# A change to a kernel

A Trainium2 kernel in raw Bass. Each change is traced through the code before it is run; then its result is given, and at the end why.

## The inputs

From the reference program:

~~~python
D_MODEL = 1024
BATCH = 1
SEQ = 1024
DEPTH = 1
D_MIX = D_MODEL
D_POOL = D_MIX // 2
POOL_WINDOWS = (2, 4, 8, 16)
N_POOL_GROUPS = len(POOL_WINDOWS)
POOL_GROUP = D_POOL // N_POOL_GROUPS
HEAD_DIM = 64
D_ATTN = D_MIX - D_POOL
N_HEADS = D_ATTN // HEAD_DIM
N_KV_HEADS = 2
GQA_GROUP = N_HEADS // N_KV_HEADS
D_KV = N_KV_HEADS * HEAD_DIM
WINDOW = 128
BLOCK = 128
IN_WIDTHS = (D_POOL, D_POOL, D_ATTN, D_KV, D_KV, D_ATTN)
D_IN = sum(IN_WIDTHS)
EPS = 1e-6
NEG_INF = -1e30
CHUNK = 64
Q_BLOCK = 128
H_FOX = 8
H_CHK = 8
W_FOX = H_FOX * HEAD_DIM
W_CHK = H_CHK * HEAD_DIM
LEFT_CHUNKS = 8
MAX_REL = 128
N_REL = 2 * MAX_REL + 1
N_BRANCH = 2
D_FF = 4 * D_MODEL
NEG = -1e30
N_IN = 3 * W_FOX + H_FOX + 3 * W_CHK + N_BRANCH * D_MODEL
SPLITS = tuple(np.cumsum([W_FOX, W_FOX, W_FOX, H_FOX, W_CHK, W_CHK, W_CHK]).tolist())
_drawn_inputs = setup_inputs
def setup_inputs(seed=0):
    out = dict(first_inputs(seed))
    for name, value in second_inputs(seed + 1).items():
        if name != "x":
            out[name + "_2"] = value
    return out
def setup_inputs(seed=0):
    import zlib
    import numpy as np
    out = dict(_drawn_inputs(seed))
    spreads = {}
    factors = {'attn_sinks': 5.432,
     'norm1_2': 8.0,
     'rel_bias_2': 3.264,
     'norm2_2': 3.597,
     'final_norm_2': 2.673}
    for name, (base, spread) in spreads.items():
        noise = np.random.default_rng([zlib.crc32(name.encode()), seed]).standard_normal(out[name].shape)
        drawn = base * np.exp(spread * noise) if base else spread * noise
        out[name] = __import__('jax').numpy.asarray(drawn.astype(out[name].dtype))
    for name, factor in factors.items():
        out[name] = (out[name] * factor).astype(out[name].dtype)
    return out
~~~

## The kernel

This version passes the check below. Parts that the changes do not touch are left out, as marked.

~~~python
from contextlib import ExitStack
import concourse.bass as bass
from concourse import mybir
ALU = mybir.AluOpType
ACT = mybir.ActivationFunctionType
F32 = mybir.dt.float32
F32R = mybir.dt.float32r
BF16 = mybir.dt.bfloat16
P = 128
S = 1024
D = 1024
NB = S // P
KT = D // P
HALF = 512
HD = 64
NH = 8
EPS = 1e-6
BIG = 1e30
# ... lines 19 to 22 left out
G_POOL = 0
G_K1, G_V1 = 6, 7
# ... lines 25 to 36 stand in the diff
CONSTS_MADE = 14
SWA, CHK, FOX = 0, 1, 2
KEY_BLOCKS = {SWA: 2, FOX: 8, CHK: 5}
PAIRS = 4
# ... lines 41 to 51 left out
            ends.append(n)
    return ends
# ... lines 54 to 61 stand in the diff
    return TWO if r in (0, 2 * PAIRS - 1) else THREE
def keys_of(kind, qb):
    n = min(qb + 1, KEY_BLOCKS[kind])
    return qb + 1 - n, n
def units_of(kind):
    out, first = [], 0
# ... lines 68 to 86 left out
        self.eng, self.sem, self.at, self.n = eng, sem, 0, 0
# ... lines 88 to 99 left out
def build(nc, x, w_in, pool_w, pool_scale, attn_sinks, w_out, norm_pre, norm_post, norm1_2, w_in_2,
# ... lines 101 to 105 left out
    x1_store = nc.dram_tensor("x1_store", (P, KT, S), F32, kind="Internal").ap()
    base = (nc.sbuf_base + 31) // 32 * 32
    KB = 1024
    used = {"top": base}
    def place(name, shape, dtype, offset):
        return nc.alloc_sbuf_tensor_at(name, shape, dtype, offset=offset)
# ... lines 112 to 118 left out
    raw = keep("raw", [P, 2, 4, P], F32)
    w_base = used["top"]
    w_hi = keep("w_hi", [P, 2, 4, P], F32R)
    w_lo = keep("w_lo", [P, 2, 4, P], F32R)
    h_hi = keep("h_hi", [P, KT, S], F32R)
    h_lo = keep("h_lo", [P, KT, S], F32R)
    rstd = keep("rstd", [P, S], F32)
    ident = keep("ident", [P, P], F32)
    ones = keep("ones", [P, P], F32R)
    rms = keep("rms", [P, 4, NB], F32)
    mean_w = keep("mean_w", [P, 1], F32)
    ident_b = keep("ident_b", [P, P], BF16)
    causal_b = keep("causal_b", [P, P], BF16)
    gains = keep("gains", [P, 5, KT], F32)
# ... lines 133 to 143 left out
    y_hi = keep("y_hi", [P, NB], F32R)
    eps_col = keep("eps_col", [P, 1], F32)
    X0 = w_base + (used["top"] - w_base + HALF - 1) // HALF * HALF
    X = place("X", [P, KT, S], F32, X0)
    O0 = X0 + 32 * KB
    O = place("O", [P, KT, S], F32, O0)
    T0 = O0 + 32 * KB
    def t_at(name, shape, dtype, kib):
        return place(name, shape, dtype, T0 + int(kib * KB))
    sq = t_at("sq", [P, 2, S], F32, 40)
    sumsq = t_at("sumsq", [P, S], F32, 48)
    diag = [t_at("diag_hi", [P, S], F32R, 40), t_at("diag_lo", [P, S], F32R, 44)]
# ... lines 156 to 177 left out
    z_swa = t_at("z_swa", [P, S], F32, 50.25)
    dist = t_at("dist", [P, 256], F32, 32)
    outside = t_at("outside", [P, 256], F32, 33)
    BUF = {SWA: dict(q=[q_st[0], q_swa1], kh=[k_hi[0]] * 2, kl=[k_lo[0]] * 2, v=[v_seq[0]] * 2,
# ... lines 182 to 189 stand in the diff
    o_lo = place("o_lo", [P, KT, S], F32R, O0)
    g_z = t_at("g_z", [P, 2, S], F32, 4)
    merge = t_at("merge", [P, KT, S], F32, 12)
    g_m = t_at("g_m", [P, 2, S], F32, 44)
    relu = t_at("relu", [P, 2, S], F32, 32)
    hid = t_at("hid", [P, 2, S], F32, 40)
    u_hi = t_at("u_hi", [P, KT, S], F32R, 0)
    u_lo = place("u_lo", [P, KT, S], F32R, O0)
    y_out = t_at("y_out", [P, 4, D], F32, 0)
    x_in = place("x_in", [P, NB, D], F32, O0)
    def f32(ap):
        return ap.bitcast(F32)
    with ExitStack() as ctx:
        ps = ctx.enter_context(nc.psum_tensor("ps", [P, 8, HALF], F32))
        def pair(n):
            return ps[:, 2 * n:2 * n + 2, :].rearrange("p b n -> p (b n)")
        def bank(n, cols=HALF):
            return ps[:, n, 0:cols]
        def sem(name):
            return ctx.enter_context(nc.semaphore(name))
# ... lines 210 to 212 left out
        raw_loaded = [sem("raw_loaded0"), sem("raw_loaded1")]
        consts_made = sem("consts_made")
        pool_made = sem("pool_made")
        hi_made = sem("hi_made")
        weights_split = sem("weights_split")
        halves_done = sem("halves_done")
        pairs_free = sem("pairs_free")
# ... lines 220 to 222 left out
        operand_hi = sem("operand_hi")
        operand_ready = sem("operand_ready")
        squared = sem("squared")
        summed = sem("summed")
        mean_done = sem("mean_done")
        root_made = sem("root_made")
        diag_made = sem("diag_made")
        spread_done = sem("spread_done")
        rstd_ready = sem("rstd_ready")
        pooled_ready = sem("pooled_ready")
# ... lines 233 to 235 left out
        act_steps = sem("act_steps")
        gated = sem("gated")
# ... lines 238 to 243 stand in the diff
        v_ready = sem("v_ready")
        scored = sem("scored")
# ... lines 246 to 250 left out
        pv_done = sem("pv_done")
        o_scaled = sem("o_scaled")
# ... lines 253 to 259 stand in the diff
        f_scaled = sem("f_scaled")
        f_exp = sem("f_exp")
# ... lines 262 to 279 left out
        w_in2_v = w_in_2.rearrange("(k p) n -> p k n", p=P)
        w_out_v = w_out.rearrange("(k p) n -> p k n", p=P)
# ... lines 282 to 287 left out
        def _(sp):
            def load(before, slot, src):
                if before is not None:
                    sp.wait_ge(weights_split, before - 1)
                    sp.sem_inc(slots_begun)
                sp.dma_start(raw[:, slot], src).then_inc(raw_loaded[slot], 16)
            def chunk(g, w, col, w_second=None, first=False):
                if not isinstance(col, int):
                    col = sp.snap(col)
                for half in range(2):
                    if w_second is None:
                        src = w[:, 4 * half:4 * half + 4, bass.ds(col, P)]
                    else:
                        src = (w, w_second)[half][:, :, bass.ds(col, P)]
                    load(None if first else 2 * g + half, half, src)
            for i in range(2):
                sp.dma_start(x_in[:, i], x[0, i * P:(i + 1) * P, :]).then_inc(x_loaded[i], 16)
            for i in range(2, NB):
                if i == 5:
                    chunk(0, w_in_v, C_POOL, first=True)
                sp.dma_start(x_in[:, i], x[0, i * P:(i + 1) * P, :]).then_inc(x_loaded[i], 16)
# ... lines 309 to 314 left out
            with sp.Fori(0, PAIRS) as j:
                chunk(G_SWA + 2 * j, w_in_v, C_Q + j * P)
# ... lines 317 to 329 stand in the diff
                        chunk(g0 + 3 * j + n, w_in2_v, cols[n] + j * P)
            with sp.Fori(0, 8) as i:
                chunk(G_GATES2 + 3 * i, w_in2_v, C_GA + i * P)
                chunk(G_GATES2 + 3 * i + 1, w_in2_v, C_GB + i * P)
# ... lines 334 to 347 left out
        def _(pool):
# ... lines 349 to 368 left out
                               base=-1, pattern=[[1, 256]], channel_multiplier=-1).then_inc(consts_made, 1)
            for h in range(NH):
# ... lines 371 to 401 stand in the diff
                half, kk = k // 4, k % 4
                if order is None:
                    order, slot = 2 * g + half, half
                else:
                    slot = order % 2
                if k == 0:
                    pe.wait_ge(pairs_free, g + 3 - dist_)
                if kk == 0:
                    pe.wait_ge(weights_split, order + 1)
                if ready is not None:
                    pe.wait_ge(ready[0], ready[1] + k)
                dst = to if split is None or half == 0 else split
                first = k == 0 or (split is not None and kk == 0)
                last = k == KT - 1 or (split is not None and kk == 3)
                w1, w2 = w_hi[:, slot, kk], w_lo[:, slot, kk]
                for n in range(2):
                    c = slice(n * HALF, (n + 1) * HALF)
                    o = bank(2 * dst + n)
                    pe.matmul(o, w1, hi[:, k, c], start=first, stop=False)
                    pe.matmul(o, w1, lo[:, k, c], start=False, stop=False)
                    mm = pe.matmul(o, w2, hi[:, k, c], start=False, stop=last)
                if kk == 3:
                    mm.then_inc(halves_done, 1)
            def chunk(g, to, dist_=2, **operand):
# ... lines 426 to 445 stand in the diff
                for b in range(NB):
                    mm = pe.transpose(ps[:, 6 + b // 4, (b % 4) * P:(b % 4 + 1) * P],
                                      tmp[:, b * P:(b + 1) * P], ident[:])
                mm.then_inc(v_turned, 1)
            def turn_heads(pair_no, qb):
                pe.wait_ge(o_scaled, 1 + 16 * pair_no + 2 * qb + 2)
                pe.wait_ge(heads_stored, 1 + pair_no * NB + qb)
                pe.transpose(bank(3, P), o_seq[:, qb % 2], ident[:]).then_inc(heads_turned, 1)
            def attention(kind, pair_no, group0, st, kv=None, g_v=None, v_no=None, g_next=None, fill=NONE,
# ... lines 455 to 458 left out
                def scores(n):
# ... lines 460 to 463 left out
                    if kind == SWA:
                        pe.wait_ge(masked, max(1, u0 + n))
                        cols = slice(k0 * P, (k0 + nk) * P)
# ... lines 467 to 573 left out
                attention(SWA, j, GROUPS[SWA] * j, j % 2, kv=j // 2, g_next=G_SWA + 2 * (j + 1),
                          fill=SWA_Q if j + 1 < PAIRS else SWA_POOL)
# ... lines 576 to 603 stand in the diff
                pe.wait_ge(staged, 5 + 2 * (r + 1))
                attention(kind, PAIRS + r, GROUP0[kind] + GROUPS[kind] * (r % PAIRS), r % 2,
                          g_v=G_HEADS2 + 3 * r + 2, v_no=r + 2, g_next=G_HEADS2 + 3 * (r + 1) + (r == 0),
                          fill=fill_of(r), ahead=r == 0)
            for k in range(KT):
                k_step(G_GATES2 + 2, k, 2, 3, hi=o_hi, lo=o_lo, ready=(branch_ready, 1), split=3)
                if k == 0:
                    turn_heads(3 * PAIRS - 1, NB - 1)
            with pe.Fori(1, 8) as i:
                g = G_GATES2 + 3 * i
                chunk(g, 0, dist_=2)
# ... lines 615 to 631 stand in the diff
                    up(i, 1)
                with pe.Fori(0, 4) as i:
                    chunk(G_MLP + 16 * c + 8 + 2 * i, 0, ready=(hidden_ready, KT * c + 1))
                    chunk(G_MLP + 16 * c + 9 + 2 * i, 1)
            def turn_result(i, ks):
                for k in ks:
                    mm = pe.transpose(ps[:, 2 * Y_PAIR[i % 4] + k // 4, (k % 4) * P:(k % 4 + 1) * P],
                                      X[:, k, i * P:(i + 1) * P], ident[:])
                if ks[-1] == KT - 1:
                    mm.then_inc(y_turned, 1)
            pe.wait_ge(x_gained, KT - 1)
            turn_result(0, range(KT - 1))
            pe.wait_ge(pairs_free, G_END + 2)
            for i in (1, 2):
                turn_result(i, range(KT - 1))
# ... lines 647 to 653 stand in the diff
                else:
                    pe.wait_ge(y_made[i % 2], (i - 4) // 2 + 1)
                turn_result(i, range(KT))
        @block.scalar
        def _(act):
            mine = Count(act, act_steps)
            def load(dst, src):
                act.dma_start(dst, src, allow_slow_non_contiguous=True).then_inc(consts_loaded, 16)
# ... lines 662 to 671 left out
            def operand_hi_k(k, src, gain, hi=h_hi):
                scale = 1.0 if gain is None else gains[:, gain, k:k + 1]
                act.activation(hi[:, k], src[:, k], ACT.Copy, scale=scale).then_inc(operand_hi, 1)
            def square(n, k, src):
                if KT * n + k >= 2:
                    act.wait_ge(summed, KT * n + k - 1)
# ... lines 678 to 685 stand in the diff
                    act.wait_ge(*readers)
                act.activation(rstd[:], pair(3), ACT.Copy).then_inc(rstd_ready, 1)
            def round_q(g, q, hh):
                act.wait_ge(pairs_free, g + 3)
                a = slice(0, HD) if hh == 0 else slice(HD, P)
                act.activation(q[a, hh], tmp[a], ACT.Copy, scale=-(HD ** -0.5)).then_inc(staged_hi, 1)
            def round_k(g, k, part):
                act.wait_ge(pairs_free, g + 3)
# ... lines 694 to 747 left out
            def pool_gate(g, g_chunk):
                act.wait_ge(pairs_free, g_chunk + 3)
                act.wait_ge(cat_ready, g)
# ... lines 751 to 756 left out
            def pair_constants(j):
                act.activation(pair_c[:, j % 2, 0:2], sinks[:, 2 * j:2 * j + 2], ACT.Copy, scale=-1.0)
                act.activation(pair_c[:, j % 2, 2:4], slopes[:, 2 * j:2 * j + 2],
                               ACT.Copy).then_inc(pair_consts, 1)
# ... lines 761 to 774 stand in the diff
            for j in range(PAIRS):
                def events(n):
                    if n == 0:
# ... lines 778 to 784 stand in the diff
                    if 1 <= n - ENDS[SWA_Q][0] <= 2:
# ... lines 786 to 804 stand in the diff
                    if kind == FOX:
                        act.dma_start(bias_fox[st][hh][:], c_rows[2 * j + hh:2 * j + hh + 1, :].broadcast_to([P, S])
# ... lines 807 to 876 left out
            act.wait_ge(halves_done, 2 * (G_OUT2 - 1))
# ... lines 878 to 880 left out
            act.wait_ge(halves_done, 2 * G_OUT2)
            for k in range(KT):
                act.dma_start(X[:, k], x1_store[:, k]).then_inc(x1_loaded[k], 16)
# ... lines 884 to 891 stand in the diff
                        g = G_MLP + 16 * c + 2 * i + b
                        act.wait_ge(pairs_free, g + 3)
                        mine.done(act.activation(hid[:, b], relu[:, b], ACT.Square))
                        mine.wait()
                        act.wait_ge(halves_done, 2 * (G_MLP + 16 * c))
                        act.activation(h_hi[:, bass.ds(2 * i + b, 1)].rearrange("p a n -> p (a n)"),
                                       hid[:, b], ACT.Copy).then_inc(hid_hi, 1)
# ... lines 899 to 907 stand in the diff
                if i >= 4:
                    act.wait_ge(out_stored[i % 4], 16)
                act.activation(y_out[:, i % 4], pair(Y_PAIR[i % 4]), ACT.Copy,
                               scale=rms[:, 2, i:i + 1]).then_inc(y_made[1], 1)
        @block.vector
        def _(dve):
            mine = Count(dve, own)
            def operand_lo(s, k, src, gain, hi=h_hi, lo=h_lo):
                dve.wait_ge(operand_hi, KT * s + k + 1)
                if gain is None:
                    ins = dve.tensor_tensor(lo[:, k], src[:, k], f32(hi[:, k]), ALU.subtract)
                else:
                    ins = dve.scalar_tensor_tensor(out=lo[:, k], in0=src[:, k], scalar=gains[:, gain, k:k + 1],
                                                   in1=f32(hi[:, k]), op0=ALU.mult, op1=ALU.subtract)
                ins.then_inc(operand_ready, 1)
            def add_square(n, k):
# ... lines 924 to 939 stand in the diff
                    mine.done(ins)
                step(dve.reciprocal(y, root))
# ... lines 942 to 959 stand in the diff
            def leave(g, to, dst, norm):
                dve.wait_ge(halves_done, 2 * g + 2)
                dve.wait_ge(rstd_ready, max(norm, 1))
                dve.tensor_tensor(dst, pair(to), rstd[:], ALU.mult).then_inc(pairs_free, 1)
                dve.wait_ge(pairs_free, g + 3)
            def rest_q(hi, q, hh):
                dve.wait_ge(staged_hi, hi + hh + 1)
                a, b = (slice(0, HD), slice(HD, P)) if hh == 0 else (slice(HD, P), slice(0, HD))
                ins = dve.scalar_tensor_tensor(out=q[b, hh], in0=tmp[a], scalar=-(HD ** -0.5),
# ... lines 969 to 971 left out
            def rest_k(hi, k, lo, part):
# ... lines 973 to 976 left out
                ins = dve.tensor_tensor(lo[dst, hh], tmp[a], f32(k[a, hh]), ALU.subtract)
# ... lines 978 to 1133 left out
                dve.wait_ge(bias_masked, j + 1)
                attention(SWA, j, GROUPS[SWA] * j, j % 2, events)
# ... lines 1136 to 1170 stand in the diff
            dve.wait_ge(staged, 6)
            leave(G_HEADS2 + 1, 2, tmp[:], 2)
            for part in K_PARTS:
# ... lines 1174 to 1176 left out
            dve.wait_ge(x1_stored, 16 * KT)
            def mask_band(r, st):
                dve.wait_ge(bias_loaded, 32 * (r + 1))
                for hh in range(2):
                    dve.memset(bias_chk[st][0:HD, hh, 576:640], BIG)
                    ins = dve.memset(bias_chk[st][HD:P, hh, 0:64], BIG)
# ... lines 1183 to 1256 left out
            def merge_branches(i):
# ... lines 1258 to 1262 left out
                dve.wait_ge(pairs_free, g + 2 + 3)
                dve.tensor_tensor(merge[:, bass.ds(i, 1)].rearrange("p a n -> p (a n)"), g_m[:, 0], g_m[:, 1],
                                  ALU.add).then_inc(merged, 1)
                dve.wait_ge(merged, i + 1)
            merge_branches(0)
            def gates(i):
                for b in range(2):
                    leave(G_GATES2 + 3 * i + b, b, g_z[:, b], 2)
            with dve.Fori(1, 7) as i:
                gates(i)
# ... lines 1273 to 1281 stand in the diff
                dve.tensor_tensor(row, pair(to), row, ALU.add).then_inc(pairs_free, 1)
# ... lines 1283 to 1291 stand in the diff
                        g = G_MLP + 16 * c + 2 * i + b
                        dve.wait_ge(halves_done, 2 * g + 2)
                        dve.wait_ge(rstd_ready, 3)
                        dve.scalar_tensor_tensor(out=relu[:, b], in0=pair(b), scalar=0.0, in1=rstd[:],
                                                 op0=ALU.max, op1=ALU.mult).then_inc(pairs_free, 1)
                        dve.wait_ge(hid_hi, KT * c + 2 * i + b + 1)
                        row = bass.ds(2 * i + b, 1)
                        dve.tensor_tensor(h_lo[:, row].rearrange("p a n -> p (a n)"), hid[:, b],
                                          f32(h_hi[:, row].rearrange("p a n -> p (a n)")),
                                          ALU.subtract).then_inc(hidden_ready, 1)
                if c < 3:
                    with dve.Fori(0, 4) as i:
                        for b in range(2):
                            g = G_MLP + 16 * c + 8 + 2 * i + b
                            dve.wait_ge(pairs_free, g + 2)
# ... lines 1307 to 1314 stand in the diff
                if i >= 4:
                    dve.wait_ge(out_stored[i % 4], 16)
                dve.tensor_scalar(y_out[:, i % 4], pair(Y_PAIR[i % 4]), rms[:, 2, i:i + 1], None,
                                  ALU.mult).then_inc(y_made[0], 1)
# ... lines 1319 to 1339 left out
~~~

## The check

Each version is built for the chip and then run in the instruction-level simulator with its race detector on. The run must end, and the outputs must be finite and agree with the reference within bounds. A version can fail by a data race, a semaphore race, a deadlock, NaN or inf, wrong values, a read of memory that it has not written, or a refusal by the build. The simulator fills memory that was never written with NaN and refuses most reads of bytes that still belong to an earlier tile.

## Change 1, to the kernel above

~~~diff
--- before.py
+++ after.py
@@ -25,12 +25,16 @@
 G_SWA = 8
 G_POOL3 = 16
 G_OUT1 = 18
-G_FORGET = 26
-G_HEADS2 = 27
-G_GATES2 = 51
-G_OUT2 = 75
-G_MLP = 83
-G_END = 147
+G_FORGET = 34
+G_HEADS2 = 35
+G_GATES2 = 59
+G_OUT2 = 83
+G_MLP = 91
+G_END = 155
+OUT1_CHUNKS = 16
+FQK_CHUNKS = 3
+RAW_ELSEWHERE = 9
+HI_ELSEWHERE = 17
 C_POOL, C_PGATE, C_Q, C_K, C_V, C_AGATE = 0, 512, 1024, 1536, 1664, 1792
 C_QA, C_KA, C_VA, C_F, C_QC, C_KC, C_VC, C_GA, C_GB = 0, 512, 1024, 1536, 1544, 2056, 2568, 3080, 4104
 CONST_LOADS = 9
@@ -54,8 +58,11 @@
 ENDS = {k: chunk_ends(k) for k in FILL}
 VALUES_PAIR, MIX_PAIR = (0, 2, 0, 0), (0, 2, 2, 2)
 Y_PAIR = (2, 0, 1, 3)
-CAT_ORDER = (0, 1, 2, 4, 5, 6, 3, 7)
+CAT_ORDER = ((0, 1, 2, 4, 5, 6, 3, 7), (0, 1, 2, 4, 5, 6, 3, 7))
 CAT_POOL, CAT_DVE = (0, 1), (2, 4, 5, 6, 3, 7)
+Y_SQUARE_BANK = 4
+X1_BANKS = ((5, 0), (7, 0))
+UPDATES = {8: (0,), 9: (1, 2), 10: (3, 4), 11: (5,), 12: (6,), 13: (7,)}
 SINK = 2 * P
 K_PARTS = [(0, 0), (0, 1), (1, 0), (1, 1)]
 def fill_of(r):
@@ -182,8 +189,14 @@
                      probs=probs_swa, probs_t=probs_t_swa, bias=bias_swa),
            FOX: dict(q=q_st, kh=k_hi, kl=k_lo, v=v_seq, probs=probs, probs_t=probs_t, bias=bias_fox),
            CHK: dict(q=q_st, kh=k_hi, kl=k_lo, v=v_seq, probs=probs, probs_t=probs_t, bias=bias_chk)}
-    addend = t_at("addend", [P, 2, S], F32, 32)
-    f_z, f_e, f_w, f_l = (place(f"f_{n}", [NH, S], F32, O0 + 4 * i * KB) for i, n in enumerate("zewl"))
+    raw_b = t_at("raw_b", [P, 2, 4, P], F32, 60)
+    w_hi_b = t_at("w_hi_b", [P, 2, 4, P], F32R, 64)
+    w_lo_b = t_at("w_lo_b", [P, 2, 4, P], F32R, 68)
+    wx_hi = t_at("wx_hi", [P, FQK_CHUNKS, 2, 4, P], F32R, 4)
+    wx_lo = t_at("wx_lo", [P, FQK_CHUNKS, 2, 4, P], F32R, 16)
+    RAW_SET, HI_SET, LO_SET = (raw, raw_b), (w_hi, w_hi_b), (w_lo, w_lo_b)
+    f_z = t_at("f_z", [NH, S], F32, 60)
+    f_e, f_w, f_l = (place(f"f_{n}", [NH, S], F32, O0 + 4 * (i + 1) * KB) for i, n in enumerate("ewl"))
     rel_in = t_at("rel_in", [NH, 257], F32, 30)
     rel_ext = t_at("rel_ext", [NH, 768], F32, 70.125)
     o_hi = place("o_hi", [P, KT, S], F32R, X0)
@@ -238,6 +251,14 @@
         cat_ready = sem("cat_ready")
         cat_lo_pool = sem("cat_lo_pool")
         cat_lo_dve = sem("cat_lo_dve")
+        raw_b_loaded = [sem("raw_b_loaded0"), sem("raw_b_loaded1")]
+        act_split = sem("act_split")
+        forget_half = sem("forget_half")
+        y_squared = sem("y_squared")
+        y_summed = sem("y_summed")
+        x1_squared = sem("x1_squared")
+        x1_summed = sem("x1_summed")
+        x1_kept = sem("x1_kept")
         staged_hi = sem("staged_hi")
         staged = sem("staged")
         v_turned = sem("v_turned")
@@ -253,7 +274,6 @@
         heads_turned = sem("heads_turned")
         heads_stored = sem("heads_stored")
         bias_loaded = sem("bias_loaded")
-        addend_made = sem("addend_made")
         x_updated = sem("x_updated")
         x1_stored = sem("x1_stored")
         x1_loaded = [sem(f"x1_loaded{k}") for k in range(KT)]
@@ -317,13 +337,18 @@
                 chunk(G_SWA + 2 * j + 1, w_in_v, C_AGATE + j * P)
             chunk(G_POOL3, w_in_v, C_POOL + 3 * P)
             chunk(G_POOL3 + 1, w_in_v, C_PGATE + 3 * P)
-            with sp.Fori(0, 8) as i:
-                chunk(G_OUT1 + i, w_out_v, i * P)
-            for half in range(2):
-                for n, col in enumerate((C_F, C_QC)):
-                    load(2 * (G_FORGET + half) + n, n, w_in2_v[:, 4 * half:4 * half + 4, col:col + P])
-            for n, col in ((1, C_KC), (2, C_VC)):
-                chunk(G_HEADS2 + n, w_in2_v, col)
+            for c in range(OUT1_CHUNKS + FQK_CHUNKS):
+                g = G_OUT1 + c
+                w, col = (w_out_v, c % 8 * P) if c < OUT1_CHUNKS else (w_in2_v, (C_F, C_QC, C_KC)[c - OUT1_CHUNKS])
+                if c == 1:
+                    sp.wait_ge(pooled_ready, 4)
+                for half in range(2):
+                    if c != 1:
+                        sp.wait_ge(weights_split, 2 * g + half - (1 if c == 0 else 3))
+                    sem_ = (raw_loaded, raw_b_loaded)[c % 2][half]
+                    sp.dma_start(RAW_SET[c % 2][:, half],
+                                 w[:, 4 * half:4 * half + 4, col:col + P]).then_inc(sem_, 16)
+            chunk(G_HEADS2 + 2, w_in2_v, C_VC)
             for g0, cols, j0 in ((G_HEADS2, (C_QC, C_KC, C_VC), 1), (G_HEADS2 + 12, (C_QA, C_KA, C_VA), 0)):
                 with sp.Fori(j0, PAIRS) as j:
                     for n in range(3):
@@ -371,31 +396,52 @@
                 pool.memset(slopes[:, h:h + 1], 2.0 ** -(h + 1)).then_inc(consts_made, 1)
             pool.memset(mean_w[:], 1.0 / D).then_inc(consts_made, 1)
             pool.tensor_scalar(ones[:], ident_b[:], 0.0, 1.0, ALU.mult, ALU.add).then_inc(consts_made, 1)
-            def chunk(g, first=False):
+            def chunk(g, first=False, raw_before=0, hi_before=0, slot_used=None):
                 for half in range(2):
-                    pool.wait_ge(raw_loaded[half], 16 * (g + 1))
-                    if not first:
+                    pool.wait_ge(raw_loaded[half], 16 * (g + 1 - raw_before))
+                    if slot_used is not None:
+                        pool.wait_ge(halves_done, slot_used + half)
+                    elif not first:
                         pool.wait_ge(halves_done, 2 * g + half - 1)
                     pool.tensor_tensor(w_hi[:, half].rearrange("p k n -> p (k n)"),
                                        raw[:, half].rearrange("p k n -> p (k n)"),
                                        f32(ones[:, 0:1]).broadcast_to([P, 4 * P]), ALU.mult).then_inc(hi_made, 1)
-                    pool.wait_ge(hi_made, 2 * g + half + 1)
+                    pool.wait_ge(hi_made, 2 * g + half + 1 - hi_before)
                     pool.tensor_tensor(w_lo[:, half], raw[:, half], f32(w_hi[:, half]),
                                        ALU.subtract).then_inc(weights_split, 1)
-            def chunks(g0, g1):
+            def chunks(g0, g1, **before):
                 with pool.Fori(g0, g1) as g:
-                    chunk(g)
+                    chunk(g, **before)
             pool.wait_ge(consts_made, CONSTS_MADE)
             chunk(0, first=True)
             chunks(1, G_OUT1 + 1)
             for k in CAT_POOL:
-                pool.wait_ge(operand_hi, KT + CAT_ORDER.index(k) + 1)
-                pool.tensor_tensor(h_lo[:, k], O[:, k], f32(h_hi[:, k]), ALU.subtract).then_inc(cat_lo_pool, 1)
-            chunks(G_OUT1 + 1, G_FORGET + 1)
-            for k in range(KT):
-                pool.wait_ge(addend_made, k + 1)
-                pool.tensor_tensor(X[:, k], X[:, k], addend[:, k % 2], ALU.add).then_inc(x_updated, 1)
-            chunks(G_FORGET + 1, G_END)
+                pool.wait_ge(operand_hi, KT + CAT_ORDER[0].index(k) + 1)
+                pool.tensor_tensor(h_lo[:, k, 0:HALF], O[:, k, 0:HALF], f32(h_hi[:, k, 0:HALF]),
+                                   ALU.subtract).then_inc(cat_lo_pool, 1)
+            for c in range(1, OUT1_CHUNKS + FQK_CHUNKS):
+                g, extra = G_OUT1 + c, c - OUT1_CHUNKS
+                for half in range(2):
+                    src = RAW_SET[c % 2][:, half]
+                    hi = HI_SET[c % 2][:, half] if extra < 0 else wx_hi[:, extra, half]
+                    lo = LO_SET[c % 2][:, half] if extra < 0 else wx_lo[:, extra, half]
+                    if half == 0 and c >= 2:
+                        pool.wait_ge(act_split, c - 1)
+                    else:
+                        if c % 2:
+                            pool.wait_ge(raw_b_loaded[half], 16 * (c // 2 + 1))
+                        else:
+                            pool.wait_ge(raw_loaded[half], 16 * (G_OUT1 + c // 2 + 1))
+                        if c == 1:
+                            pool.wait_ge(cat_ready, 4)
+                        elif extra < 0:
+                            pool.wait_ge(halves_done, 2 * g + half - 3)
+                        pool.tensor_tensor(hi.rearrange("p k n -> p (k n)"), src.rearrange("p k n -> p (k n)"),
+                                           f32(ones[:, 0:1]).broadcast_to([P, 4 * P]), ALU.mult).then_inc(hi_made, 1)
+                        pool.wait_ge(hi_made, 2 * (G_OUT1 + 1) + (half + 1 if c == 1 else c + 1))
+                    pool.tensor_tensor(lo, src, f32(hi), ALU.subtract).then_inc(weights_split, 1)
+            chunk(G_HEADS2 + 2, raw_before=RAW_ELSEWHERE, hi_before=HI_ELSEWHERE, slot_used=2 * (G_OUT1 + 14) + 1)
+            chunks(G_HEADS2 + 3, G_END, raw_before=RAW_ELSEWHERE, hi_before=HI_ELSEWHERE)
         @block.tensor
         def _(pe):
             def k_step(g, k, to, dist_, hi=h_hi, lo=h_lo, ready=None, split=None, order=None):
@@ -426,20 +472,36 @@
                 for k in range(KT):
                     k_step(g, k, to, dist_, **operand)
             def mean_square(n):
-                pe.wait_ge(summed, KT * (n + 1))
-                if n == 2:
-                    pe.wait_ge(addend_made, KT)
-                for b in range(NB):
-                    mm = pe.matmul(ps[:, 6, b:b + 1], sumsq[:, b * P:(b + 1) * P], mean_w[:],
+                tokens = range(NB)
+                if n in (1, 2):
+                    pe.wait_ge(y_summed, KT * n)
+                    tokens = range(4 * (n - 1), 4 * n)
+                elif n == 3:
+                    pe.wait_ge(x1_summed, 2 * KT)
+                else:
+                    pe.wait_ge(summed, KT * (1 + max(n - 3, 0)))
+                for i, b in enumerate(tokens):
+                    mm = pe.matmul(ps[:, 6, i:i + 1], sumsq[:, b * P:(b + 1) * P], mean_w[:],
                                    start=True, stop=True)
                 mm.then_inc(mean_done, 1)
             def spread_rms(n):
                 for part in range(2):
                     pe.wait_ge(diag_made, 2 * n + part + 1)
+                    if n in (1, 2):
+                        mm = pe.matmul(bank(8 - n), ones[:], diag[part][:, (n - 1) * HALF:n * HALF],
+                                       start=part == 0, stop=part == 1)
+                        continue
                     for b in range(2):
                         mm = pe.matmul(bank(6 + b), ones[:], diag[part][:, b * HALF:(b + 1) * HALF],
                                        start=part == 0, stop=part == 1)
                 mm.then_inc(spread_done, 1)
+            def half_step(k, n, to, w1, w2):
+                half, kk = k // 4, k % 4
+                c = slice(n * HALF, (n + 1) * HALF)
+                o = bank(to)
+                pe.matmul(o, w1[:, half, kk], h_hi[:, k, c], start=k == 0, stop=False)
+                pe.matmul(o, w1[:, half, kk], h_lo[:, k, c], start=False, stop=False)
+                return pe.matmul(o, w2[:, half, kk], h_hi[:, k, c], start=False, stop=k == KT - 1)
             def turn_v(g_v, pair_no, group0):
                 pe.wait_ge(pairs_free, g_v + 3)
                 pe.wait_ge(turned_copied, 1 + group0)
@@ -576,28 +638,52 @@
             turn_heads(PAIRS - 1, NB - 1)
             pe.wait_ge(masked, 1 + PAIRS * 16)
             mix(3)
-            for k in CAT_ORDER:
-                if k in CAT_POOL:
-                    pe.wait_ge(cat_lo_pool, CAT_POOL.index(k) + 1)
-                else:
-                    pe.wait_ge(cat_lo_dve, CAT_DVE.index(k) + 1)
-                k_step(G_OUT1, k, 0, 1)
-            chunk(G_OUT1 + 1, 1)
-            with pe.Fori(1, 4) as i:
-                chunk(G_OUT1 + 2 * i, 0)
-                chunk(G_OUT1 + 2 * i + 1, 1)
-            mean_square(1)
-            spread_rms(1)
+            for c in range(OUT1_CHUNKS):
+                g, n, i = G_OUT1 + c, c // 8, c % 8
+                pe.wait_ge(pairs_free, g + 3 - (1 if c == 0 else 2))
+                if c == 8:
+                    pe.wait_ge(cat_lo_dve, len(CAT_DVE) + KT)
+                for k in CAT_ORDER[0] if c == 0 else range(KT):
+                    if c == 0 and k in CAT_POOL:
+                        pe.wait_ge(cat_lo_pool, CAT_POOL.index(k) + 1)
+                    elif c == 0:
+                        pe.wait_ge(cat_lo_dve, CAT_DVE.index(k) + 1)
+                    if k % 4 == 0:
+                        pe.wait_ge(weights_split, 2 * g + k // 4 + 1)
+                    mm = half_step(k, n, 2 * (i % 2) + n, HI_SET[c % 2], LO_SET[c % 2])
+                    if k % 4 == 3:
+                        mm.then_inc(halves_done, 1)
+                    if c == 8 and k == 4:
+                        mean_square(1)
+                    if c == 9 and k == 3:
+                        spread_rms(1)
+            pe.wait_ge(x1_summed, KT)
+            for f in range(FQK_CHUNKS):
+                for k in range(KT):
+                    if f == 0:
+                        pe.wait_ge(operand_ready, KT + k + 1)
+                    if k % 4 == 0:
+                        pe.wait_ge(weights_split, 2 * (G_FORGET + f) + k // 4 + 1)
+                    mm = half_step(k, 0, 2 * f, wx_hi[:, f], wx_lo[:, f])
+                    if f == 0 and k == KT - 1:
+                        mm.then_inc(forget_half, 1)
+                    if f == 0 and k == 3:
+                        mean_square(2)
+                    if f == 1 and k == 3:
+                        spread_rms(2)
+            pe.wait_ge(pairs_free, G_OUT1 + OUT1_CHUNKS + 2)
             for k in range(KT):
-                for n in range(2):
-                    k_step(G_FORGET + n, k, n, 2, ready=(operand_ready, KT + 1),
-                           order=2 * (G_FORGET + k // 4) + n)
-            chunk(G_HEADS2 + 1, 2, dist_=3)
-            mean_square(2)
+                pe.wait_ge(operand_ready, 2 * KT + k + 1)
+                for f in range(FQK_CHUNKS):
+                    mm = half_step(k, 1, 2 * f + 1, wx_hi[:, f], wx_lo[:, f])
+                    if k % 4 == 3:
+                        mm.then_inc(halves_done, 1)
             for k in range(KT):
                 k_step(G_HEADS2 + 2, k, 0, 3)
-                if k == 3:
-                    spread_rms(2)
+                if k == 1:
+                    mean_square(3)
+                if k == 5:
+                    spread_rms(3)
             chunk(G_HEADS2 + 3, 1, dist_=3)
             for r in range(2 * PAIRS):
                 kind = CHK if r < PAIRS else FOX
@@ -615,17 +701,17 @@
                 chunk(g + 1, 1, dist_=3)
                 chunk(g + 2, 2, dist_=3, hi=o_hi, lo=o_lo, split=3)
             with pe.Fori(0, 4) as i:
-                chunk(G_OUT2 + 2 * i, 0, ready=(operand_ready, 2 * KT + 1))
+                chunk(G_OUT2 + 2 * i, 0, ready=(operand_ready, 3 * KT + 1))
                 chunk(G_OUT2 + 2 * i + 1, 1)
             for c in range(4):
                 def up(i, b):
-                    chunk(G_MLP + 16 * c + 2 * i + b, b, hi=u_hi, lo=u_lo, ready=(operand_ready, 3 * KT + 1))
+                    chunk(G_MLP + 16 * c + 2 * i + b, b, hi=u_hi, lo=u_lo, ready=(operand_ready, 4 * KT + 1))
                 first = 0
                 if c == 0:
                     up(0, 0)
-                    mean_square(3)
+                    mean_square(4)
                     up(0, 1)
-                    spread_rms(3)
+                    spread_rms(4)
                     first = 1
                 with pe.Fori(first, 4) as i:
                     up(i, 0)
@@ -647,7 +733,7 @@
             pe.wait_ge(x_gained, KT)
             for i in range(3):
                 turn_result(i, [KT - 1])
-            mean_square(4)
+            mean_square(5)
             for i in range(3, NB):
                 if i == 3:
                     pe.wait_ge(mean_read, 1)
@@ -678,8 +764,10 @@
                 act.activation(sq[:, k % 2], src[:, k], ACT.Square).then_inc(squared, 1)
             def inverse_rms(n, readers):
                 act.wait_ge(mean_done, n + 1)
-                act.activation(rms[:, 1], bank(6, NB), ACT.Sqrt, bias=eps_col[:, 0:1]).then_inc(root_made, 1)
-                if n in (1, 4):
+                cols = 4 if n in (1, 2) else NB
+                act.activation(rms[:, 1, 0:cols], bank(6, cols), ACT.Sqrt,
+                               bias=eps_col[:, 0:1]).then_inc(root_made, 1)
+                if n in (1, 2, 5):
                     return
                 act.wait_ge(spread_done, n + 1)
                 if readers is not None:
@@ -761,14 +849,15 @@
             def gate_of(j):
                 act.wait_ge(pairs_free, G_SWA + 2 * j + 1 + 3)
                 act.activation(O[:, 4 + j], z_swa[:], ACT.Silu).then_inc(gated, 1)
-            def concatenated(k):
+            def concatenated(h, k):
                 if k == 0:
                     act.wait_ge(halves_done, 2 * G_OUT1)
                 if k == 3:
                     act.wait_ge(cat_ready, 4)
                 if k >= 4:
-                    act.wait_ge(heads_stored, 1 + (k - 3) * NB)
-                operand_hi_k(k, O, None)
+                    act.wait_ge(heads_stored, 1 + (k - 4) * NB + 4 * (h + 1))
+                c = slice(h * HALF, (h + 1) * HALF)
+                act.activation(h_hi[:, k, c], O[:, k, c], ACT.Copy).then_inc(operand_hi, 1)
             pair_constants(0)
             for hh in range(2):
                 round_q(G_SWA, q_st[0], hh)
@@ -778,7 +867,7 @@
                         gate_of(j)
                     if j + 1 == PAIRS:
                         if n >= 16:
-                            concatenated(CAT_ORDER[n - 16])
+                            concatenated(0, CAT_ORDER[0][n - 16])
                         return
                     if n == 2:
                         pair_constants(j + 1)
@@ -786,19 +875,59 @@
                         round_q(G_SWA + 2 * (j + 1), BUF[SWA]["q"][(j + 1) % 2], n - ENDS[SWA_Q][0] - 1)
                 attention(SWA, j, GROUPS[SWA] * j, j % 2, events)
             pool_gate(3, G_POOL3 + 1)
-            for k in CAT_ORDER[3:]:
-                concatenated(k)
+            for k in CAT_ORDER[0][3:]:
+                concatenated(0, k)
+            def weights_hi(c):
+                g, extra = G_OUT1 + c, c - OUT1_CHUNKS
+                if c % 2:
+                    act.wait_ge(raw_b_loaded[0], 16 * (c // 2 + 1))
+                else:
+                    act.wait_ge(raw_loaded[0], 16 * (G_OUT1 + c // 2 + 1))
+                if extra < 0:
+                    act.wait_ge(halves_done, 2 * g - 3)
+                hi = HI_SET[c % 2][:, 0] if extra < 0 else wx_hi[:, extra, 0]
+                act.activation(hi.rearrange("p k n -> p (k n)"), RAW_SET[c % 2][:, 0].rearrange("p k n -> p (k n)"),
+                               ACT.Copy).then_inc(act_split, 1)
+            def x1_tile(h, k):
+                n, c = KT * h + k, slice(h * HALF, (h + 1) * HALF)
+                act.wait_ge(x_updated, n + 1)
+                x1 = bank(X1_BANKS[h][k % 2])
+                act.activation(h_hi[:, k, c], x1, ACT.Copy, scale=gains[:, 2, k:k + 1]).then_inc(operand_hi, 1)
+                act.activation(X[:, k, c], x1, ACT.Copy).then_inc(x1_kept, 1)
+                if n >= 2:
+                    act.wait_ge(x1_summed, n - 1)
+                act.activation(sq[:, k % 2, c], x1, ACT.Square).then_inc(x1_squared, 1)
+            def store_x1(k):
+                act.wait_ge(x1_kept, KT + k + 1)
+                act.dma_start(x1_store[:, k], X[:, k]).then_inc(x1_stored, 16)
+            for c in range(OUT1_CHUNKS):
+                n, i = c // 8, c % 8
+                if c + 2 < OUT1_CHUNKS:
+                    weights_hi(c + 2)
+                if c == 0:
+                    for k in CAT_ORDER[1]:
+                        concatenated(1, k)
+                if 13 <= c < 15:
+                    weights_hi(c + 3)
+                act.wait_ge(halves_done, 2 * (G_OUT1 + c) + 2)
+                y = bank(2 * (i % 2) + n)
+                if c:
+                    act.wait_ge(y_summed, c)
+                act.activation(bank(Y_SQUARE_BANK), y, ACT.Square).then_inc(y_squared, 1)
+                act.activation(O[:, i, n * HALF:(n + 1) * HALF], y, ACT.Copy,
+                               scale=gains[:, 1, i:i + 1]).then_inc(pairs_free, 1)
+                if c == 8:
+                    inverse_rms(1, None)
+                for k in UPDATES.get(c, ()):
+                    x1_tile(0, k)
+            weights_hi(OUT1_CHUNKS + 2)
+            inverse_rms(2, None)
             for k in range(KT):
-                act.wait_ge(pairs_free, G_OUT1 + k + 3)
-                square(1, k, O)
-            inverse_rms(1, None)
-            for k in range(KT):
-                act.wait_ge(x_updated, k + 1)
-                operand_hi_k(k, X, 2)
-                act.dma_start(x1_store[:, k], X[:, k]).then_inc(x1_stored, 16)
-            for k in range(KT):
-                square(2, k, X)
-            inverse_rms(2, (pairs_free, G_OUT1 + 2))
+                x1_tile(1, k)
+                if k:
+                    store_x1(k - 1)
+            store_x1(KT - 1)
+            inverse_rms(3, (pairs_free, G_OUT1 + 2))
             act.wait_ge(band_stored, 16 * NH)
             def load_bias(kind, j, st):
                 for hh in range(2):
@@ -884,8 +1013,8 @@
             for k in range(KT):
                 act.wait_ge(pairs_free, G_OUT2 + k + 3)
                 operand_hi_k(k, X, 3, u_hi)
-                square(3, k, X)
-            inverse_rms(3, (pairs_free, G_OUT2 + 2))
+                square(1, k, X)
+            inverse_rms(4, (pairs_free, G_OUT2 + 2))
             for c in range(4):
                 def up(i):
                     for b in range(2):
@@ -899,9 +1028,9 @@
                 mine.loop(4, 2, up)
             for k in range(KT):
                 act.wait_ge(pairs_free, G_END - KT + k + 3)
-                square(4, k, X)
+                square(2, k, X)
                 act.activation(X[:, k], X[:, k], ACT.Copy, scale=gains[:, 4, k:k + 1]).then_inc(x_gained, 1)
-            inverse_rms(4, None)
+            inverse_rms(5, None)
             act.wait_ge(scale_ready, 1)
             for i in range(1, NB, 2):
                 act.wait_ge(y_turned, i + 1)
@@ -924,16 +1053,17 @@
                 dve.wait_ge(squared, KT * n + k + 1)
                 if k == 0:
                     if n:
-                        dve.wait_ge(mean_done, n)
+                        dve.wait_ge(mean_done, n + 3)
                     dve.tensor_copy(sumsq[:], sq[:, 0]).then_inc(summed, 1)
                 else:
                     dve.wait_ge(summed, KT * n + k)
                     dve.tensor_tensor(sumsq[:], sumsq[:], sq[:, k % 2], ALU.add).then_inc(summed, 1)
             def inverse_root(n):
                 dve.wait_ge(root_made, n + 1)
-                ms, root, y, t = (rms[:, c] for c in range(4))
-                ins = dve.tensor_scalar(ms, bank(6, NB), EPS, None, ALU.add)
-                if n == 4:
+                cols = 4 if n in (1, 2) else NB
+                ms, root, y, t = (rms[:, c, 0:cols] for c in range(4))
+                ins = dve.tensor_scalar(ms, bank(6, cols), EPS, None, ALU.add)
+                if n == 5:
                     ins.then_inc(mean_read, 1)
                     dve.wait_ge(mean_read, 1)
                 else:
@@ -942,18 +1072,19 @@
                 step(dve.tensor_tensor(t, ms, y, ALU.mult))
                 step(dve.tensor_tensor(t, t, y, ALU.mult))
                 step(dve.tensor_scalar(t, t, -0.5, 1.5, ALU.mult, ALU.add))
-                if n == 4:
+                if n == 5:
                     dve.tensor_tensor(y, y, t, ALU.mult).then_inc(scale_ready, 1)
                     return
                 step(dve.tensor_tensor(y, y, t, ALU.mult))
-                step(dve.tensor_scalar(y_hi[:], y, 1.0, None, ALU.mult))
-                for part, col in enumerate((f32(y_hi[:]), t)):
-                    dve.tensor_tensor(diag[part][:].rearrange("p (b n) -> p b n", n=P),
-                                      ident[:].rearrange("p (a n) -> p a n", a=1).broadcast_to([P, NB, P]),
-                                      col.rearrange("p (b a) -> p b a", a=1).broadcast_to([P, NB, P]),
+                step(dve.tensor_scalar(y_hi[:, 0:cols], y, 1.0, None, ALU.mult))
+                tokens = slice((n - 1) * HALF, n * HALF) if n in (1, 2) else slice(0, S)
+                for part, col in enumerate((f32(y_hi[:, 0:cols]), t)):
+                    dve.tensor_tensor(diag[part][:, tokens].rearrange("p (b n) -> p b n", n=P),
+                                      ident[:].rearrange("p (a n) -> p a n", a=1).broadcast_to([P, cols, P]),
+                                      col.rearrange("p (b a) -> p b a", a=1).broadcast_to([P, cols, P]),
                                       ALU.mult).then_inc(diag_made, 1)
                     if part == 0:
-                        step(dve.tensor_tensor(t, y, f32(y_hi[:]), ALU.subtract))
+                        step(dve.tensor_tensor(t, y, f32(y_hi[:, 0:cols]), ALU.subtract))
             def step(ins):
                 mine.done(ins)
                 mine.wait()
@@ -1136,35 +1267,74 @@
             for j in range(PAIRS):
                 swa_pair(j)
             store(PAIRS - 1, NB - 1)
+            def cat_lo(h, k):
+                c = slice(h * HALF, (h + 1) * HALF)
+                dve.wait_ge(operand_hi, KT * (h + 1) + CAT_ORDER[h].index(k) + 1)
+                dve.tensor_tensor(h_lo[:, k, c], O[:, k, c], f32(h_hi[:, k, c]),
+                                  ALU.subtract).then_inc(cat_lo_dve, 1)
             for k in CAT_DVE:
                 if k == 3:
                     dve.wait_ge(gated, 8)
                     pool_out(3)
-                dve.wait_ge(operand_hi, KT + CAT_ORDER.index(k) + 1)
-                dve.tensor_tensor(h_lo[:, k], O[:, k], f32(h_hi[:, k]), ALU.subtract).then_inc(cat_lo_dve, 1)
-            dve.wait_ge(cat_lo_pool, len(CAT_POOL))
+                cat_lo(0, k)
+            for k in CAT_ORDER[1]:
+                cat_lo(1, k)
+            def add_y(c):
+                n, i = c // 8, c % 8
+                sums = sumsq[:, n * HALF:(n + 1) * HALF]
+                dve.wait_ge(y_squared, c + 1)
+                if i == 0:
+                    dve.tensor_copy(sums, bank(Y_SQUARE_BANK)).then_inc(y_summed, 1)
+                else:
+                    dve.wait_ge(y_summed, c)
+                    dve.tensor_tensor(sums, bank(Y_SQUARE_BANK), sums, ALU.add).then_inc(y_summed, 1)
+            def add_x1(h, k):
+                n, c = KT * h + k, slice(h * HALF, (h + 1) * HALF)
+                dve.wait_ge(x1_squared, n + 1)
+                if k == 0:
+                    dve.wait_ge(mean_done, 2 + h)
+                    dve.tensor_copy(sumsq[:, c], sq[:, k % 2, c]).then_inc(x1_summed, 1)
+                else:
+                    dve.wait_ge(x1_summed, n)
+                    dve.tensor_tensor(sumsq[:, c], sumsq[:, c], sq[:, k % 2, c], ALU.add).then_inc(x1_summed, 1)
+            def rest_x1(h, k):
+                n, c = KT * h + k, slice(h * HALF, (h + 1) * HALF)
+                dve.wait_ge(operand_hi, 3 * KT + n + 1)
+                dve.scalar_tensor_tensor(out=h_lo[:, k, c], in0=bank(X1_BANKS[h][k % 2]), scalar=gains[:, 2, k:k + 1],
+                                         in1=f32(h_hi[:, k, c]), op0=ALU.mult,
+                                         op1=ALU.subtract).then_inc(operand_ready, 1)
+                add_x1(h, k)
+            def update(h, k):
+                n, c = KT * h + k, slice(h * HALF, (h + 1) * HALF)
+                x1 = bank(X1_BANKS[h][k % 2])
+                if k == 0:
+                    dve.wait_ge(spread_done, 2 + h)
+                if k >= 2:
+                    dve.wait_ge(x1_squared, n - 1)
+                    dve.wait_ge(operand_ready, KT + n - 1)
+                step(dve.tensor_tensor(x1, O[:, k, c], bank(7 - h), ALU.mult))
+                dve.tensor_tensor(x1, x1, X[:, k, c], ALU.add).then_inc(x_updated, 1)
+                if k:
+                    rest_x1(h, k - 1)
+            for c in range(OUT1_CHUNKS):
+                add_y(c)
+                if c == 7:
+                    dve.wait_ge(cat_lo_pool, len(CAT_POOL))
+                    inverse_root(1)
+                for k in UPDATES.get(c, ()):
+                    update(0, k)
+                if c == 13:
+                    rest_x1(0, KT - 1)
+            inverse_root(2)
+            dve.wait_ge(forget_half, 1)
+            dve.wait_ge(weights_split, 2 * G_HEADS2 + 2)
+            step(dve.tensor_copy(f_z[:, 0:HALF], bank(0)[0:NH]))
             for k in range(KT):
-                dve.wait_ge(halves_done, 2 * (G_OUT1 + k) + 2)
-                dve.tensor_copy(O[:, k], pair(k % 2)).then_inc(pairs_free, 1)
-                add_square(1, k)
-            inverse_root(1)
-            dve.wait_ge(spread_done, 2)
-            def add_post(k):
-                if k >= 2:
-                    dve.wait_ge(x_updated, k - 1)
-                dve.scalar_tensor_tensor(out=addend[:, k % 2], in0=O[:, k], scalar=gains[:, 1, k:k + 1],
-                                         in1=pair(3), op0=ALU.mult, op1=ALU.mult).then_inc(addend_made, 1)
-            add_post(0)
-            add_post(1)
-            for k in range(KT):
-                if k + 2 < KT:
-                    add_post(k + 2)
-                operand_lo(2, k, X, 2)
-            dve.wait_ge(halves_done, 2 * G_HEADS2 + 2)
-            dve.tensor_copy(f_z[:], pair(0)[0:NH]).then_inc(pairs_free, 1)
-            for k in range(KT):
-                add_square(2, k)
-            inverse_root(2)
+                update(1, k)
+            rest_x1(1, KT - 1)
+            dve.wait_ge(halves_done, 2 * (G_FORGET + FQK_CHUNKS))
+            dve.tensor_copy(f_z[:, HALF:S], bank(1)[0:NH]).then_inc(pairs_free, 1)
+            inverse_root(3)
             leave(G_HEADS2, 1, tmp[:], 2)
             for hh in range(2):
                 rest_q(12, q_st[0], hh)
@@ -1273,9 +1443,9 @@
                 merge_branches(i)
             gates(KT - 1)
             for k in range(KT - 1):
-                operand_lo(3, k, merge, None)
+                operand_lo(5, k, merge, None)
             merge_branches(KT - 1)
-            operand_lo(3, KT - 1, merge, None)
+            operand_lo(5, KT - 1, merge, None)
             def add_to_residual(g, to, n):
                 dve.wait_ge(halves_done, 2 * g + 2)
                 row = X[:, bass.ds(n, 1)].rearrange("p a n -> p (a n)")
@@ -1283,9 +1453,9 @@
             for k in range(KT):
                 dve.wait_ge(x1_loaded[k], 16)
                 add_to_residual(G_OUT2 + k, k % 2, k)
-                operand_lo(4, k, X, 3, u_hi, u_lo)
-                add_square(3, k)
-            inverse_root(3)
+                operand_lo(6, k, X, 3, u_hi, u_lo)
+                add_square(1, k)
+            inverse_root(4)
             for c in range(4):
                 with dve.Fori(0, 4) as i:
                     for b in range(2):
@@ -1307,8 +1477,8 @@
                             add_to_residual(g, b, 2 * i + b)
             for k in range(KT):
                 add_to_residual(G_END - KT + k, k % 2, k)
-                add_square(4, k)
-            inverse_root(4)
+                add_square(2, k)
+            inverse_root(5)
             dve.wait_ge(scale_ready, 1)
             for i in range(0, NB, 2):
                 dve.wait_ge(y_turned, i + 1)
~~~

### Trace

1. The diff, in order:
- Constants: eight more chunks; `CAT_ORDER` becomes two tuples; bank tables and `UPDATES` appear.
- SBUF: `addend` goes. `raw_b`, `w_hi_b`, `w_lo_b` take T0+60..72 KiB, `wx_hi`/`wx_lo` 4..28, `f_z` 60..64.
- Semaphores: `act_split`, `y_squared`, `y_summed`, `x1_squared`, `x1_summed`, `x1_kept`, `forget_half`, `raw_b_loaded` are new; `addend_made` goes.
- SP and Pool: OUT1 and F/Q/K weights alternate between two sets; Act makes half 0 of the hi parts.
- PE: 16 half-width chunks, then F/Q/K in two token halves; norms 1 and 2 are split by tokens, and 3 to 5 are renumbered.
- Act: y squares go to bank 4, y to `O`, x1 tiles are read out of PSUM.
- DVE: `add_y`, `update`, `rest_x1`, `add_x1` replace the old residual path; counts are renumbered.

2. Chunk numbers. OUT1 is g=18..33, F/Q/K 34..36, V 37. Even c uses `raw` ten times (0..18) and odd c uses `raw_b` nine times. Chunk 37 waits for 16*(38-9)=464, which is 29 loads: 18+10+1. `hi_made` is 38 after g=18, 40 after c=1, then one per chunk to 57 at c=18; chunk 37 waits for 2*37+1-17=58 after its own first increment. Counts agree.

3. Weight slot reuse. SP at c≥2 waits `weights_split` 2g+half-3, exactly the split of chunk g-2, same half; c=0 waits 35 and 36, the splits of g=17. Act's `weights_hi(2)` waits `halves_done` 37. In c=0 PE runs k=0,1,2,4,5,6,3,7, so 37 comes after k=3 and all half-0 steps are finished. Chunk 37 waits 65+half, the halves of c=14, last user of `w_hi`. Closed.

4. Can SP, Pool, Act and PE block each other? At c=13 Act does `weights_hi(15)` (63, half 0 of c=13) and `weights_hi(16)`. That load needs split 65, c=14 half 0, which needs only `act_split` 13, already made at c=12; the earlier c=13 half 1 needs `halves_done` 60, c=11. At c=14, `weights_hi(17)` needs split 67, c=15 half 0, with `act_split` 14 present. `weights_hi(18)` needs 69, c=16 half 0. No cycle. `slots_begun` loses increments here; no printed line waits on it, and a hidden waiter cannot be judged.

5. Norm 1. `mean_square(1)` in c=8 waits `y_summed` 8. DVE reaches 8 at `add_y(7)` and enters `inverse_root(1)`. Act at c=8 needs `y_summed` 8, makes its square and the root. PE spreads in c=9 at k=3 to bank 7, and of `pairs_free` needs only c=7 freed (28). Then `update(0, 0)` sees `spread_done` 2. Progress holds.

6. x1 loop. Tile 2: DVE needs `x1_squared` 1 and `operand_ready` 9, both from tile 0, then `rest_x1(0, 1)`. Act's third square needs `x1_summed` 1. Tile 7 at c=13 is followed by `rest_x1(0, 7)`. For h=1, n=8..15, `rest_x1` waits `operand_hi` 24+n+1: 8 norm and 16 concat increments precede, so correct. Later `operand_lo` indices 5 and 6 match 40 and 48. PE's `operand_ready` bases 8, 16, 24, 32 match.

7. PSUM banks. Out chunks use 0/2 for n=0, 1/3 for n=1; y squares 4; mean 6; spreads 7 then 6; x1 5/0 then 7/0. Bank 0's last n=0 chunk is c=6, read by Act before `update(0, 1)`, which follows `y_squared` 10. F/Q/K half 0 writes 0, 2, 4 after `x1_summed` 8; bank 4 is covered for f=2 by `y_summed` 16 inside `mean_square(2)`. Is F in bank 0 overwritten by tile 1 of h=1? `step(dve.tensor_copy(f_z[:, 0:HALF], bank(0)[0:NH]))` runs first. Half 1 writes 1, 3, 5 after `pairs_free` 36. V's pair 0 waits 37, after the second `f_z` copy. Closed for writes.

8. Reads against reads. `rest_x1` waits only for the first of Act's three reads of an x1 bank (`operand_hi`). Act's Copy to `X` and its Square can then overlap DVE's read of the same bank: tile 1 at c=9, and every h=1 tile. Tile 0 is ordered by `y_squared` 10. The Trainium skill's PSUM page counts ScalarE reads against VectorE reads on one bank and quadrant as collisions. Bytes are not altered by either side. The check speaks of a bank conflict, but whether its detector counts two reads is not shown. This stays open.

9. SBUF overlaps. `sq` and `diag` share 40..48 KiB. Norm 1's diag uses 40..42 and 44..46, and h=0 squares reuse it only after `spread_done` 2; norm 2 and h=1 use the other halves likewise. `sumsq` first halves are reset after `mean_done` 2, second after 3. `f_z` shares bytes with `raw_b`; DVE first waits `weights_split` 72, so c=17 has consumed both halves. `wx` is last read before `halves_done` 74, and the second `f_z` copy, `leave` and later staging follow it. `w_lo_b` overlaps `rel_ext` at 70.125; the lines that use `rel_ext` are left out, so that lifetime cannot be decided.

10. O, X and operands. Act writes `O[:, i]` first half after c's matmuls, which needed all h=0 lo parts, the Pool ones included; the second half after `cat_lo_dve` 14. `update(1, 7)` reads O written after `y_squared` 16, but `root_made` 3 comes from a later Act instruction, and ScalarE's queue is FIFO by the Trainium skill's PSUM page. `h_hi` first half is rewritten only after c=9 began, when PE reads the second half. `store_x1(k)` waits `x1_kept` 8+k+1, both halves. `heads_stored` 1+8(k-4)+4 covers four blocks, and +8 all.

11. Operand legality. `update` reads one PSUM and one SBUF tensor, then writes fp32; `add_y` and `rest_x1` have one PSUM input each. Act squares PSUM to PSUM in fp32. No GpSimd operand is in PSUM. Each matmul output is one bank. `rstd_ready` still counts 1, 2, 3 for n=0, 3, 4, so `leave` with norm 2 and the MLP's 3 hold. `summed` 16 and 24 and `mean_done` 4 and 5 match.

12. Forecast. The counts, reuse waits and arithmetic all close. The riskiest access is `rest_x1`'s read of an x1 bank; its value is ordered by the `operand_hi` wait and its reuse by `x1_squared` and `operand_ready`, leaving only read-with-read overlap, which would show as B if counted. The hidden `rel_ext` lifetime is a lesser risk. A pass is more likely than not.

Verdict before the run: it passes the check (chance of passing: 66 in 100).

### Result

The version failed with a data race.

~~~text
PsumBankConflict: PSUM bank conflict (core 0): DVE READ(ps) and the earlier Activation READ(ps) both use PSUM bank 0, partitions 0-31, and nothing orders them: the earlier instruction is Activation instruction #264 and engine DVE is only synchronized with Activation instructions through #262.
Prior Instruction I-9708 : ACT Activation out=[dt.float32@sq_77_set+1024:[[2048, 128], [1, 512]]] in=[dt.float32@ps_set:[[4096, 128], [1, 512]], 0, 1, 0] func=ActivationFunctionType.Square  update:S[x1_squared]++1
Current Instruction I-12190 : DVE TensorScalarPtr wait:S[operand_hi]>=26 out=[dt.float32r@h_lo_53_set+1024:[[8192, 128], [1, 512]]] in=[dt.float32@ps_set:[[4096, 128], [1, 512]], dt.float32@gains_61_set+17:[[40, 128], [1, 1]], dt.float32@h_hi_52_set+1024:[[8192, 128], [1, 512]]] op0=AluOpType.mult reverse0=False op1=AluOpType.subtract reverse1=False apply_transpose=False is_tensor_scalar_addr=False is_scalar_tensor_tensor=True is_tensor_tensor_scan=False negate_second_output=False  update:S[operand_ready]++1
~~~

## Trying a fix

Step 8 found this: DVE #12190 in `rest_x1(0, 1)` waits only `operand_hi` 26, Activation #262, while `Square` #264 may still read bank 0. A repair can supply `x1_squared` n+1 before that read; `add_x1` waits for it too late.

~~~diff
--- before.py
+++ after.py
@@ -1301,4 +1301,5 @@
                 n, c = KT * h + k, slice(h * HALF, (h + 1) * HALF)
                 dve.wait_ge(operand_hi, 3 * KT + n + 1)
+                dve.wait_ge(x1_squared, n + 1)
                 dve.scalar_tensor_tensor(out=h_lo[:, k, c], in0=bank(X1_BANKS[h][k % 2]), scalar=gains[:, 2, k:k + 1],
                                          in1=f32(h_hi[:, k, c]), op0=ALU.mult,
~~~

`x1_squared` n+1 comes from the last of the three Activation reads of tile n, so both halves of the tokens are covered. `add_x1` already needed the same count, and the square of tile n needs only `x1_summed` n-1, so no cycle is added. Other bank handovers appear ordered. The remaining risk is a fault after c=9 that this one hid, chiefly the lifetime of `rel_ext` over `w_lo_b`, whose lines are left out. Chance of passing: 82 in 100.

The patched version passed the check.

The run confirms that the added wait removes the reported conflict and deadlocks nothing; the patched version was not run on a chip. It cures the fault: Square is Activation's last read of the bank. It gives up the overlap of DVE's read with the Copy to `X` and the Square. "needs only `x1_summed` n-1" is false: the Square also follows `x_updated` n+1, which `update` raises earlier, so no cycle arises.

## Why change 1 failed

The deciding rule is in the Trainium skill's PSUM page: two engines on one bank and quadrant at once conflict, reads against reads included. Before the change no such pair existed here, since only DVE's `tensor_copy` read the output chunks from PSUM, and both engines read x1 from `X` in SBUF.

A chip would be harmed whenever the reads overlap: that page measured ScalarE read with VectorE read raising `PSUM_COLLISION`, status 1004, with colliding readers mostly getting wrong data. This kernel on a chip: not run.

The trace in hindsight. Step 8 found the pair and cited the page that counts such reads as collisions. It then left the matter open with "whether its detector counts two reads is not shown", and step 12 forecast a pass. Its sentence "The check speaks of a bank conflict" is false: the check names a data race and no bank conflict. The cited rule includes reads, and that should have decided for a failure.

"Bytes are not altered by either side" was also a bad comfort: the same page says colliding reads return wrong data. Step 12's "leaving only read-with-read overlap" makes light of the same fault.

Step 8's list was short as well. Tile 3, consumed in `update(0, 4)` at c=10, and tile 7, consumed at c=13 right after its update, had no later `y_squared` wait either. The patch covers them, since it sits in `rest_x1`.

The `rel_ext` overlap of steps 9 and 12 was only a doubt; the patched version passes, and the patch does not touch that overlap.

To carry over. When a change lets ScalarE and VectorE both read a PSUM bank, check that the second engine's wait covers the first engine's last read of that bank and quadrant. A wait on the first of several reads leaves a conflict, though nobody writes, unless another wait orders the later reads, as `y_squared` 10 did for tile 0.
